# A change to a kernel

A Trainium2 kernel in Tile. Each change is traced through the code before it is run; then its result is given, and at the end why.

## The inputs

From the reference program:

~~~python
D_MODEL = 1024
BATCH = 1
SEQ = 128
DEPTH = 1
DEC_BATCH = 1
DEC_SEQ = 1024
PAST_LEN = 128
GRID_W = 64
POOL_GROUPS = 4
POOL_GROUP_WIDTH = 128
POOL_WIDTH = POOL_GROUPS * POOL_GROUP_WIDTH
POOL_WINDOWS = (2, 4, 8, 16)
LRU_WIDTH = D_MODEL
LRU_HEADS = 16
LRU_HEAD_DIM = LRU_WIDTH // LRU_HEADS
CONV_WIDTH = 4
CONV_LEFT = 2
LRU_C = 8.0
N_EXPERTS = 16
EXPERT_FF = 2048
CAPACITY_FACTOR = 2
N_MOD = 6
IN_WIDTH = POOL_WIDTH + LRU_WIDTH + 2 * D_MODEL
EPS = 1e-6
kernel_name = 'hybrid_pool_rglru_ecmoe_diffusion_step'
_drawn_inputs = setup_inputs
def setup_inputs(seed: int = 0) -> dict:
    key = jax.random.key(seed)
    ks = jax.random.split(key, 32)
    f32 = jnp.float32
    D, P, R, H, Dh, E, F = D_MODEL, POOL_WIDTH, LRU_WIDTH, LRU_HEADS, LRU_HEAD_DIM, N_EXPERTS, EXPERT_FF
    def nrm(k, shape, s):
        return jax.random.normal(k, shape, f32) * s
    a0 = jax.random.uniform(ks[19], (DEPTH, 2, R), f32, 0.9, 0.999)
    return {
        'x_prompt': nrm(ks[0], (BATCH, SEQ, D), 1.0),
        'x_sample': nrm(ks[1], (DEC_BATCH, DEC_SEQ, D), 1.0),
        'state_lru': nrm(ks[2], (DEC_BATCH, DEPTH, 2, R), 0.5),
        'c': nrm(ks[3], (DEC_BATCH, D), 1.0),
        'c_ctx': nrm(ks[4], (D,), 1.0),
        'norm1_g': 1.0 + nrm(ks[5], (DEPTH, D), 0.02),
        'norm2_g': 1.0 + nrm(ks[6], (DEPTH, D), 0.02),
        'final_g': 1.0 + nrm(ks[7], (D,), 0.02),
        'w_mod': nrm(ks[8], (DEPTH, D, N_MOD * D), 0.5 * D ** -0.5),
        'b_mod': nrm(ks[9], (DEPTH, N_MOD * D), 0.02),
        'w_in': nrm(ks[10], (DEPTH, D, IN_WIDTH), D ** -0.5),
        'pool_w': nrm(ks[11], (DEPTH, POOL_GROUPS, POOL_GROUP_WIDTH, POOL_GROUP_WIDTH), POOL_GROUP_WIDTH ** -0.5),
        'pool_scale': 1.0 + nrm(ks[12], (DEPTH, P), 0.02),
        'conv_w': nrm(ks[13], (DEPTH, CONV_WIDTH, R), CONV_WIDTH ** -0.5),
        'conv_b': nrm(ks[14], (DEPTH, R), 0.02),
        'lru_wr': nrm(ks[15], (DEPTH, 2, H, Dh, Dh), Dh ** -0.5),
        'lru_br': nrm(ks[16], (DEPTH, 2, R), 0.02),
        'lru_wi': nrm(ks[17], (DEPTH, 2, H, Dh, Dh), Dh ** -0.5),
        'lru_bi': nrm(ks[18], (DEPTH, 2, R), 0.02),
        'lru_lambda': jnp.log(a0) - jnp.log1p(-a0),
        'w_br_pool': nrm(ks[20], (DEPTH, P, D), P ** -0.5),
        'w_br_lru': nrm(ks[21], (DEPTH, R, D), R ** -0.5),
        'w_out': nrm(ks[22], (DEPTH, D, D), D ** -0.5),
        'router_w': nrm(ks[23], (DEPTH, D, E), D ** -0.5),
        'exp_w1': nrm(ks[24], (DEPTH, E, D, F), D ** -0.5),
        'exp_w3': nrm(ks[25], (DEPTH, E, D, F), D ** -0.5),
        'exp_w2': nrm(ks[26], (DEPTH, E, F, D), F ** -0.5),
    }
def setup_inputs(seed=0):
    import zlib
    import numpy as np
    out = dict(_drawn_inputs(seed))
    spreads = {}
    factors = {'state_lru': 6.698,
     'norm1_g': 3.91,
     'norm2_g': 8.0,
     'final_g': 7.812,
     'pool_scale': 8.0,
     'lru_br': 8.0,
     'lru_bi': 7.358,
     'conv_b': 3.486}
    for name, (base, spread) in spreads.items():
        noise = np.random.default_rng([zlib.crc32(name.encode()), seed]).standard_normal(out[name].shape)
        drawn = base * np.exp(spread * noise) if base else spread * noise
        out[name] = jnp.asarray(drawn.astype(out[name].dtype))
    for name, factor in factors.items():
        out[name] = (out[name] * factor).astype(out[name].dtype)
    return out
~~~

## The kernel

This version passes the check below. Parts that the changes do not touch are left out, as marked.

~~~python
from contextlib import ExitStack
import concourse.bass as bass
import concourse.tile as tile
from concourse import mybir
from concourse._compat import with_exitstack
from concourse.masks import make_identity
F32 = mybir.dt.float32
F32R = mybir.dt.float32r
BF16 = mybir.dt.bfloat16
I32 = mybir.dt.int32
U32 = mybir.dt.uint32
AF = mybir.ActivationFunctionType
OP = mybir.AluOpType
AX = mybir.AxisListType
PSUM = bass.MemoryType.PSUM
DRAM = bass.MemoryType.DRAM
P = 128
D = 1024
KD = D // P
SP = 128
SL = 1024
T = SP + SL
NT = T // P
CH = 384
NCH = T // CH
PW = 512
KP = PW // P
E = 16
# ... lines 29 to 32 left out
S = CAP + PCAP
EPS = 1e-6
LW = 1161
LT = 1158
LL = 130
GW = 64
WINDOWS = (2, 4, 8, 16)
@with_exitstack
def hybrid_step_kernel(ctx: ExitStack, tc: tile.TileContext, x_prompt, x_sample, state_lru, c, c_ctx,
                       norm1_g, norm2_g, final_g, w_mod, b_mod, w_in, pool_w, pool_scale, conv_w, conv_b,
                       lru_wr, lru_br, lru_wi, lru_bi, lru_lambda, w_br_pool, w_br_lru, w_out, router_w,
                       exp_w1, exp_w3, exp_w2, y_prompt, y_sample, new_state):
    nc = tc.nc
    V, A, G, PE, SY = nc.vector, nc.scalar, nc.gpsimd, nc.tensor, nc.sync
    def x_rows(i):
        return x_prompt[0] if i == 0 else x_sample[0, (i - 1) * P:i * P, :]
    const = ctx.enter_context(tc.tile_pool(name="const", bufs=1))
    dram = ctx.enter_context(tc.tile_pool(name="dram", bufs=1, space=DRAM))
    tpp = ctx.enter_context(tc.tile_pool(name="tpp", bufs=2, space=PSUM))
# ... lines 52 to 58 stand in the diff
    hn_d = dram.tile([T, D], F32, name="hn_d")
    x3_d = dram.tile([SL, D], F32, name="x3_d")
    wstk = ExitStack()
    wp = wstk.enter_context(tc.tile_pool(name="wp", bufs=3, side="right"))
    p1 = ExitStack()
    big = p1.enter_context(tc.tile_pool(name="big", bufs=1))
    pst = ExitStack()
    ini = pst.enter_context(tc.tile_pool(name="ini", bufs=1))
    par_a = ini.tile([P, P], F32, name="par_a")
    par_b = ini.tile([P, P], F32, name="par_b")
# ... lines 69 to 79 stand in the diff
    for nm, ap, n in (("state", state_lru, 16), ("bm", b_mod, 48), ("ps", pool_scale, 4)):
        IB[nm] = ofs
        A.dma_start(par_b[ofs:ofs + n], flat(ap, n))
        ofs += n
    n_b = ofs
    ident = const.tile([P, P], F32, name="ident")
    make_identity(nc, ident)
    col_a = const.tile([P, P], F32, name="col_a")
    col_b = const.tile([P, P], F32, name="col_b")
    tpa = tp_tile()
    PE.transpose(tpa[:, :n_a], par_a[:n_a], ident[:n_a, :n_a])
    A.copy(col_a[:, :n_a], tpa[:, :n_a])
    tpb = tp_tile()
    PE.transpose(tpb[:, :n_b], par_b[:n_b], ident[:n_b, :n_b])
    V.tensor_copy(col_b[:, :n_b], tpb[:, :n_b])
    def ca(nm, j):
        return col_a[:, IA[nm] + j:IA[nm] + j + 1]
    def cb(nm, j):
        return col_b[:, IB[nm] + j:IB[nm] + j + 1]
    sil = const.tile([P, 2, KD], F32, name="sil")
    A.activation(sil[:, 0, :], col_a[:, IA["ctx"]:IA["ctx"] + KD], AF.Silu)
# ... lines 101 to 103 left out
    cond = const.tile([P, KD, P], F32R, name="cond")
# ... lines 105 to 117 left out
    def softplus():
        A.activation(l_a, lamc, AF.Abs)
        A.activation(l_e, l_a, AF.Exp, scale=-1.0)
        V.tensor_scalar(l_z, l_e, 2.0, None, op0=OP.add)
        V.reciprocal(l_z, l_z)
        V.tensor_tensor(l_z, l_e, l_z, op=OP.mult)
        V.tensor_tensor(l_q, l_z, l_z, op=OP.mult)
        V.tensor_scalar(l_a, l_q, 1.0 / 17.0, 1.0 / 15.0, op0=OP.mult, op1=OP.add)
        for n in (13, 11, 9, 7, 5, 3, 1):
            V.tensor_tensor(l_a, l_a, l_q, op=OP.mult)
            V.tensor_scalar(l_a, l_a, 1.0 / n, None, op0=OP.add)
        V.tensor_tensor(l_a, l_a, l_z, op=OP.mult)
        V.tensor_scalar(l_e, lamc, -1.0, 0.0, op0=OP.mult, op1=OP.max)
        V.scalar_tensor_tensor(l_a, l_a, 2.0, l_e, op0=OP.mult, op1=OP.add)
        V.tensor_scalar(pk, l_a, 8.0, None, op0=OP.mult)
        V.tensor_scalar(nk, l_a, -8.0, None, op0=OP.mult)
    def rms(ss, tag, n):
        v = const.tile([P, n], F32, name=f"rv_{tag}")
        r = const.tile([P, n], F32, name=f"rr_{tag}")
        q = const.tile([P, n], F32, name=f"rq_{tag}")
        def go(s):
            V.tensor_scalar(v[:, s], ss[:, s], 1.0 / D, EPS, op0=OP.mult, op1=OP.add)
            A.activation(r[:, s], v[:, s], AF.Sqrt)
            V.reciprocal(q[:, s], r[:, s])
            V.tensor_tensor(q[:, s], q[:, s], v[:, s], op=OP.mult)
            V.tensor_tensor(q[:, s], q[:, s], r[:, s], op=OP.add)
            V.tensor_scalar(q[:, s], q[:, s], 0.5, None, op0=OP.mult)
            V.reciprocal(r[:, s], q[:, s])
# ... lines 146 to 152 stand in the diff
    ss2 = const.tile([P, NT], F32, name="ss2")
    ss3 = const.tile([P, NT], F32, name="ss3")
# ... lines 155 to 162 stand in the diff
        return acc.tile([P, 3, 512], F32, name="a3")
    def split(raw):
        hi = wp.tile([P, 1024], F32R, name="hi")
        lo = wp.tile([P, 1024], F32R, name="lo")
        sh = list(raw.shape[1:])
        h, l = hi, lo
        if len(sh) == 2:
            h = hi[:, :sh[0] * sh[1]].rearrange("p (a b) -> p a b", a=sh[0])
            l = lo[:, :sh[0] * sh[1]].rearrange("p (a b) -> p a b", a=sh[0])
        A.copy(h, raw)
        V.tensor_tensor(l, raw, h.bitcast(F32), op=OP.subtract)
        return h, l
    def raw_tile():
        return wp.tile([P, 1024], F32, name="raw", bufs=4)
    def mm3(out, whi, wlo, xhi, xlo, first, last):
        PE.matmul(out, whi, xhi, start=first, stop=False)
        PE.matmul(out, whi, xlo, start=False, stop=False)
        PE.matmul(out, wlo, xhi, start=False, stop=last)
    hn_hi = big.tile([P, KD, T], F32R, name="hn_hi", tag="H1")
    hn_lo = big.tile([P, KD, T], F32R, name="hn_lo", tag="H2")
# ... lines 183 to 281 stand in the diff
    for a, b in ((0, 2), (LL, LL + 2), (1156, LW)):
        G.memset(vpad[:, a:b], 0.0)
    graw = lp.tile([P, 4, P], F32, name="graw")
    G.memset(graw, 0.0)
    LR = {}
# ... lines 287 to 298 stand in the diff
            V.scalar_tensor_tensor(vc, vpad[:, o:o + LT], ca("cw", 8 * k + j), vc, op0=OP.mult, op1=OP.add)
        vhi = lp.tile([P, LT], F32R, name="vhi")
        vlo = lp.tile([P, LT], F32R, name="vlo")
        V.tensor_copy(vhi, vc)
        G.tensor_tensor(vlo, vc, vhi.bitcast(F32), op=OP.subtract)
        ghi = lp.tile([P, 4, P], F32R, name="ghi")
        glo = lp.tile([P, 4, P], F32R, name="glo")
        V.tensor_copy(ghi, graw)
        V.tensor_tensor(glo, graw, ghi.bitcast(F32), op=OP.subtract)
        if j + 1 < KD:
            load_gates(j + 1)
        LR[j] = (vc, vhi, vlo, ghi, glo)
    def gates(j):
        vc, vhi, vlo, ghi, glo = LR[j]
        gt = []
        for m in range(4):
            a3 = acc_tile()
            for ch in range(3):
                cs = slice(ch * 386, (ch + 1) * 386)
                mm3(a3[:, ch, :386], ghi[:, m, :], glo[:, m, :], vhi[:, cs], vlo[:, cs], True, True)
            r = lp.tile([P, LT], F32, name="gate", bufs=4)
            A.activation(r.rearrange("p (a b) -> p a b", a=3), a3[:, :, :386], AF.Sigmoid,
                         bias=ca("br" if m < 2 else "bi", 8 * (m % 2) + j))
            gt.append(r)
        tt = []
        for z in range(2):
            t = lp.tile([P, LT], F32, name="lt", bufs=2)
            A.activation(t, gt[z], AF.Tanh, scale=pk[:, 8 * z + j:8 * z + j + 1])
            tt.append(t)
        for z in range(2):
# ... lines 329 to 335 stand in the diff
            A.activation(tt[z], tt[z], AF.Sqrt)
            V.tensor_tensor(gt[2 + z], gt[2 + z], tt[z], op=OP.mult)
        for z in range(2):
            for n, (a, b) in enumerate(((0, SP), (LL, LL + SL))):
                init = 0.0 if n == 0 else cb("state", 8 * z + j)
                o, aa, uu = (t[:, a:b] for t in (tt[z], gt[z], gt[2 + z]))
                if z:
                    o, aa, uu = o[:, ::-1], aa[:, ::-1], uu[:, ::-1]
# ... lines 344 to 358 stand in the diff
        pp = pool_sb["pool"] = ppk.enter_context(tc.tile_pool(name="pp", bufs=1))
        pool_sb["pad"] = ppad = pp.tile([P, PADT], F32, name="ppad")
        G.memset(ppad, 0.0)
        pool_sb["icl"] = icl = pp.tile([P, 4, GW], F32, name="icl")
        pool_sb["icp"] = icp = pp.tile([P, 4, P], F32, name="icp")
        for g, w in enumerate(WINDOWS):
            for t, n in ((icl, GW), (icp, P)):
                G.memset(t[:, g, :], 1.0 / w)
                for q in range(w // 2):
# ... lines 368 to 375 stand in the diff
        V.tensor_tensor(pwl, pwr, pwh.bitcast(F32), op=OP.subtract)
    def pool_evac(g, a3):
        pp, ppad = pool_sb["pool"], pool_sb["pad"]
        lat = ppad[:, :PADL].rearrange("p (r c) -> p r c", c=80)[:, :, 8:8 + GW]
        pro = ppad[:, PADL + 8:PADL + 8 + SP]
        A.copy(pro, a3[:, 0, :SP])
        A.copy(lat[:, 0:4], a3[:, 0, SP:CH].rearrange("p (r c) -> p r c", c=GW))
        for q in range(2):
            A.copy(lat[:, 4 + 6 * q:10 + 6 * q], a3[:, 1 + q, :CH].rearrange("p (r c) -> p r c", c=GW))
        cur, a, b = ppad, 0, PADT
        bufs = [pp.tile([P, PADT], F32, name=f"pw{i}") for i in range(2)]
        for n in range(g + 1):
            nx = bufs[n % 2]
            l, r = (1, 0) if n == 0 else (1 << (n - 1), 1 << (n - 1))
            V.tensor_tensor(nx[:, a + l:b - r], cur[:, a:b - r - l], cur[:, a + l + r:b], op=OP.add)
            cur, a, b = nx, a + l, b - r
        pl = bufs[(g + 1) % 2][:, :T]
        cl = cur[:, :PADL].rearrange("p (r c) -> p r c", c=80)[:, :, 8:8 + GW]
        cp = cur[:, PADL + 8:PADL + 8 + SP]
        pll = pl[:, SP:].rearrange("p (r c) -> p r c", c=GW)
        icb = pool_sb["icl"][:, g, None, :].to_broadcast([P, 16, GW])
        V.tensor_tensor(pll, cl, icb, op=OP.mult)
# ... lines 398 to 407 stand in the diff
        a3 = acc_tile()
        for ch in range(NCH):
            cs = slice(ch * CH, (ch + 1) * CH)
            mm3(a3[:, ch, :CH], pool_sb["pwh"][:, g, :], pool_sb["pwl"][:, g, :], ph[:, cs], plo[:, cs], True, True)
# ... lines 412 to 425 stand in the diff
            hi, lo = w[h]
            for k in range(4):
# ... lines 428 to 436 stand in the diff
            V.scalar_tensor_tensor(modcol[:, 2 + z, :], modc[:, 2, z, :8], 1.0, col_a[:, IA["n2"]:IA["n2"] + KD],
                                   op0=OP.add, op1=OP.mult)
            V.tensor_copy(modcol[:, 4 + z, :], modc[:, 1, z, 8:])
# ... lines 440 to 551 stand in the diff
            A.copy(mg_hi[:, j, :], g)
# ... lines 553 to 564 stand in the diff
    wo_lo = big.tile([P, KD, D], F32R, name="wo_lo", tag="H1")
    wos = []
    for k in range(4):
        wos.append(raw_tile())
        SY.dma_start(wos[k], w_out[0, k * P:(k + 1) * P, :])
    for k in range(KD):
        for h in range(2):
            hs = slice(h * 512, (h + 1) * 512)
            A.copy(wo_hi[:, k, hs], wos[k][:, hs])
            (G if k % 4 == 3 else V).tensor_tensor(wo_lo[:, k, hs], wos[k][:, hs], wo_hi[:, k, hs].bitcast(F32),
                                                   op=OP.subtract)
# ... lines 576 to 589 stand in the diff
    def load_mrows(z):
        mrows[z] = (tk.tile([P, D], F32, name="s2r", bufs=1), tk.tile([P, D], F32, name="t2r", bufs=1))
        SY.dma_start(mrows[z][0], row(2 + z))
        SY.dma_start(mrows[z][1], row(4 + z))
    for z in range(2):
        SY.dma_start(g1r[z], row(z))
    load_mrows(0)
    x2s = {}
    def project(i, h):
# ... lines 599 to 605 stand in the diff
        for k in range(KD):
            mm3_t(ps, mg_hi[:, k, ts], mg_lo[:, k, ts], wo_hi[:, k, hs], wo_lo[:, k, hs], k == 0, k == KD - 1)
        tmp = tk.tile([P, 512], F32, name="tmp", bufs=1)
        V.tensor_tensor(tmp, ps, g1r[z][:, hs], op=OP.mult)
        V.tensor_tensor(x2s[i][:, hs], x2s[i][:, hs], tmp, op=OP.add)
    def mm3_t(out, xhi, xlo, whi, wlo, first, last):
        PE.matmul(out, xhi, whi, start=first, stop=False)
        PE.matmul(out, xlo, whi, start=False, stop=False)
        PE.matmul(out, xhi, wlo, start=False, stop=last)
    hns = {}
    def norm2(i):
        z = 1 if i else 0
        x2 = x2s[i]
        hn = tk.tile([P, D], F32, name="hn", bufs=2)
        A.activation(hn, x2, AF.Square, accum_out=ss2[:, i:i + 1])
        go2(slice(i, i + 1))
        V.scalar_tensor_tensor(hn, x2, rs2[:, i:i + 1], mrows[z][0], op0=OP.mult, op1=OP.mult)
        V.tensor_tensor(hn, hn, mrows[z][1], op=OP.add)
# ... lines 624 to 629 left out
    def router(i):
# ... lines 631 to 638 left out
        for k in range(KD):
            PE.matmul(t[:E, :P], rw[:, k, :], ht[:, k, :], start=k == 0, stop=k == KD - 1)
        lt = tk.tile([E, P], F32, name="lt2")
        A.copy(lt, t[:E, :P])
        t = tp_tile()
        PE.transpose(t[:, :E], lt, ident[:E, :E])
        A.copy(lg[:, i, :], t[:, :E])
    steps = [(0, 0), (1, 0)]
    for i in range(NT):
        steps.append((i, 1))
        if i + 2 < NT:
            steps.append((i + 2, 0))
    done = []
    for i, h in steps:
        project(i, h)
        if h == 1:
            if done:
                router(done.pop())
            norm2(i)
            done.append(i)
# ... lines 659 to 664 stand in the diff
    V.tensor_reduce(mx, lg, axis=AX.X, op=OP.max)
    V.tensor_tensor(lg, lg, mx[:, :, None].to_broadcast([P, NT, E]), op=OP.subtract)
    A.activation(lg, lg, AF.Exp)
    V.tensor_reduce(mx, lg, axis=AX.X, op=OP.add)
    V.reciprocal(mx, mx)
    V.tensor_tensor(lg, lg, mx[:, :, None].to_broadcast([P, NT, E]), op=OP.mult)
    for g in range(3):
        t = tp_tile()
        for q in range(3):
            PE.transpose(t[:E, q * P:(q + 1) * P], lg[:, 3 * g + q, :], ident)
        A.copy(aff[:, g * CH:(g + 1) * CH], t[:E, :CH])
    pval = sm.tile([E, PCAP], F32, name="pval")
    pidx = sm.tile([E, PCAP], U32, name="pidx")
    pixf = sm.tile([E, PCAP], F32, name="pixf")
    lval = sm.tile([E, CAP], F32, name="lval")
    lidx = sm.tile([E, CAP], U32, name="lidx")
    lixf = sm.tile([E, CAP], F32, name="lixf")
    def choose(a, val, idx, n):
        for r in range(n // 8):
            s = slice(8 * r, 8 * r + 8)
# ... lines 685 to 710 left out
    ep = pe.enter_context(tc.tile_pool(name="ep", bufs=1, reuse_waits="tile"))
# ... lines 712 to 725 left out
    RB, HB = 3, 6
    raw, hl = {}, {}
    def load_chunk(n):
        if n < NC:
            r = ep.tile([P, 4, 512], F32, name="raw", bufs=RB)
            SY.dma_start(r, chunks[n].rearrange("(k p) f -> p k f", p=P))
            raw[n] = r
    def split_chunk(n):
# ... lines 734 to 736 left out
        hi = ep.tile([P, 4, 512], F32R, name="hi", bufs=HB)
        lo = ep.tile([P, 4, 512], BF16, name="lo", bufs=HB)
# ... lines 739 to 743 left out
    def x_fetch(src, idx, tag="xg"):
        xg = ep.tile([P, D], F32, name="xg", tag=tag, bufs=2 if tag == "rows" else 1)
        G.indirect_dma_start(out=xg, out_offset=None, in_=src,
                             in_offset=bass.IndirectOffsetOnAxis(ap=idx, axis=0))
# ... lines 748 to 755 left out
    def x_cols(e, xg):
        if e % 8 == 0:
            pg = x_fetch(hn_d[:, :], pgi[:, e // 8:e // 8 + 1], "rows")
            xp = ep.tile([P, KD, P], F32, name="xp")
# ... lines 760 to 765 left out
        x2 = ep.tile([P, KD, 2 * S], F32R, name="x2", bufs=2)
# ... lines 767 to 772 left out
    G.iota(iot, pattern=[[1, P]], base=0, channel_multiplier=0, allow_small_or_imprecise_dtypes=True)
# ... lines 774 to 797 left out
        G.indirect_dma_start(out=x3_d[:, :], out_offset=bass.IndirectOffsetOnAxis(ap=lgi[:, e:e + 1], axis=0),
                             in_=rows, in_offset=None, compute_op=OP.add)
# ... lines 800 to 821 left out
    X = {0: x_cols(0, x_fetch(hn_d[:, :], lgn[:, 0:1]))}
# ... lines 823 to 826 left out
    for e in range(E):
        x2, xb = X.pop(e)
# ... lines 829 to 878 left out
    A.dma_start(fg, bass.AP(tensor=final_g.tensor, offset=final_g.offset, ap=[[0, P], [1, D]]))
# ... lines 880 to 883 left out
            x3 = ep.tile([P, 4, 512], F32, name="raw", bufs=RB).rearrange("p a b -> p (a b)")[:, :D]
            SY.dma_start(x3, x3_d[(i - 1) * P:i * P, :])
        o = ep.tile([P, D], F32, name="rows", bufs=2)
        A.activation(o, x3, AF.Square, accum_out=ss3[:, i:i + 1])
# ... lines 888 to 895 left out
def kernel(**inputs):
# ... lines 897 to 903 left out
    for name in _INS:
        a = _np.ascontiguousarray(inputs[name])
        arrays[f"in_{name}_dram"] = a
        args.append(nc.dram_tensor(f"in_{name}_dram", a.shape, _mybir.dt.from_np(a.dtype), kind="ExternalInput").ap())
    for i, (shape, dtype) in enumerate(_OUTS):
        dt = _mybir.dt.from_np(_np.dtype(dtype))
        args.append(nc.dram_tensor(f"out_{i}_dram", shape, dt, kind="ExternalOutput").ap())
# ... lines 911 to 914 left out
~~~

## The check

Each version is built for the chip and then run in the instruction-level simulator with its race detector on. The run must end, and the outputs must be finite and agree with the reference within bounds. A version can fail by a data race, a semaphore race, a deadlock, NaN or inf, wrong values, a read of memory that it has not written, or a refusal by the build. The simulator fills memory that was never written with NaN and refuses most reads of bytes that still belong to an earlier tile. Tile gives a tile its slot at its first write; tiles of one tag take their slots in the order in which the code first writes them, while other ready work may be reordered; a deadlock over slots is found when the kernel is built.

## Change 1, to the kernel above

~~~diff
--- before.py
+++ after.py
@@ -52,7 +52,8 @@
     ctx.enter_context(tc.manual_schedule())
     def tp_tile():
         return tpp.tile([P, 512], F32, name="tp")
-    y_d = dram.tile([KD, P, T], F32, name="y_d")
+    yh_d = dram.tile([KD, P, T], F32R, name="yh_d")
+    yl_d = dram.tile([KD, P, T], F32R, name="yl_d")
     m_d = dram.tile([KD, P, T], F32, name="m_d")
     g2_d = dram.tile([KD, P, T], F32, name="g2_d")
     rows_d = dram.tile([8, D], F32, name="rows_d")
@@ -69,11 +70,11 @@
     def flat(ap, n):
         return bass.AP(tensor=ap.tensor, offset=ap.offset, ap=[[P, n], [1, P]])
     IA, ofs = {}, 0
-    for q, (nm, ap, n) in enumerate((("c", c, 8), ("ctx", c_ctx, 8), ("n1", norm1_g, 8), ("n2", norm2_g, 8),
+    for nm, ap, n in (("c", c, 8), ("ctx", c_ctx, 8), ("n1", norm1_g, 8), ("n2", norm2_g, 8),
                                      ("cw", conv_w, 32), ("cb", conv_b, 8), ("br", lru_br, 16),
-                                     ("bi", lru_bi, 16), ("lam", lru_lambda, 16))):
+                                     ("bi", lru_bi, 16), ("lam", lru_lambda, 16)):
         IA[nm] = ofs
-        (A if q % 2 else SY).dma_start(par_a[ofs:ofs + n], flat(ap, n))
+        A.dma_start(par_a[ofs:ofs + n], flat(ap, n))
         ofs += n
     n_a = ofs
     IB, ofs = {}, 0
@@ -146,7 +147,6 @@
         return r, go
     modc = const.tile([P, 3, 2, 16], F32, name="modc")
     s1 = const.tile([P, 2, KD], F32, name="s1")
-    s2c = const.tile([P, 2, KD], F32, name="s2c")
     modcol = const.tile([P, 8, KD], F32, name="modcol")
     st_c = const.tile([P, 2, KD], F32, name="st_c")
     ss1 = const.tile([P, NT], F32, name="ss1")
@@ -155,8 +155,6 @@
     rs1, go1 = rms(ss1, "a", NT)
     rs2, go2 = rms(ss2, "b", NT)
     rs3, go3 = rms(ss3, "c", NT)
-    rw = const.tile([P, KD, E], F32, name="rw")
-    lg = const.tile([P, NT, E], F32, name="lg")
     pa = ExitStack()
     acc = pa.enter_context(tc.tile_pool(name="acc", bufs=2, space=PSUM))
     def acc_tile():
@@ -183,99 +181,149 @@
     wm = w_mod[0]
     pmod = ExitStack()
     mrp = pmod.enter_context(tc.tile_pool(name="mrp", bufs=1, side="right"))
-    mrow = mrp.tile([4, 2048], F32, name="mrow")
-    mflat = mrp.tile([64, P], F32, name="mflat")
-    def mod_cols(g):
-        for r in range(4):
-            SY.dma_start(mflat[r * 16:(r + 1) * 16], mrow[r:r + 1].rearrange("o (a b) -> o a b", a=16))
+    def mod_cols(g, a0, na, mrow):
         t = tp_tile()
-        PE.transpose(t[:, :64], mflat, ident[:64, :64])
-        lo = const.tile([P, 32], F32, name=f"mlo{g}")
-        A.copy(lo, t[:, 32:64])
-        V.tensor_tensor(lo, t[:, :32], lo, op=OP.add)
-        for z in range(2):
-            V.tensor_tensor(modc[:, g, z, :], lo[:, z * 16:(z + 1) * 16],
-                            col_b[:, IB["bm"] + g * 16:IB["bm"] + (g + 1) * 16], op=OP.add)
-    with ExitStack() as p0:
-        xp = p0.enter_context(tc.tile_pool(name="xp", bufs=4))
-        xtp = p0.enter_context(tc.tile_pool(name="xtp", bufs=1))
-        xt = xtp.tile([P, KD, T], F32, name="xt")
-        xts = {}
-        def load_x(i):
-            xi = xp.tile([P, D], F32, name="xi")
-            SY.dma_start(xi, x_rows(i))
-            xts[i] = xi
-        wraw = {}
-        def load_wm(q):
-            r = raw_tile()
-            SY.dma_start(r, wm[(q // 2) * P:(q // 2 + 1) * P, (q % 2) * 1024:(q % 2 + 1) * 1024])
-            wraw[q] = r
-        for i in range(4):
-            load_x(i)
-        for q in range(4):
-            load_wm(q)
-        junk = xtp.tile([P, D], F32, name="junk")
-        for i in range(NT):
-            A.activation(junk, xts[i], AF.Square, accum_out=ss1[:, i:i + 1])
-            go1(slice(i, i + 1))
-            V.tensor_scalar(xts[i], xts[i], rs1[:, i:i + 1], None, op0=OP.mult)
+        for a in range(na):
+            PE.transpose(t[:, 4 * a:4 * a + 4], mrow[:, a * P:(a + 1) * P], ident[:4, :4])
+        tv = t[:, :4 * na].rearrange("p (a r) -> p a r", r=4)
+        bm = col_b[:, IB["bm"] + g * 16 + a0:IB["bm"] + g * 16 + a0 + na]
+        mtmp = mrp.tile([P, na, 2], F32, name="mtmp", bufs=2)
+        V.tensor_tensor(mtmp, tv[:, :, 0:2], bm[:, :, None].to_broadcast([P, na, 2]), op=OP.add)
+        V.tensor_tensor(modc[:, g, :, a0:a0 + na].rearrange("p z a -> p a z"), tv[:, :, 2:4], mtmp, op=OP.add)
+    seq = []
+    for j in range(8):
+        seq += [("v", j), ("g2", j)]
+    seq += [("g1", 0)] + [("p", j) for j in range(4)] + [("g1", 1), ("bp", 0), ("bp", 1)]
+    for j in range(2, 8):
+        seq += [("g1", j), ("bp", j)]
+    seq += [("bl", j) for j in range(8)]
+    full = []
+    n = 0
+    for jb in seq:
+        if jb[0] != "v" and jb[0] != "g2" and n < 16:
+            full.append(("m", n))
+            n += 1
+        full.append(jb)
+    seq = [("v", 0), ("v", 1), ("g2", 0), ("g2", 1)] + full[4:]
+    first = {"v": 512, "p": 0, "g1": 1536, "g2": 2560, "bp": 0, "bl": 0}
+    need = []
+    for i, (kind, j) in enumerate(seq):
+        if kind == "m":
             for h in range(2):
-                t = tp_tile()
-                for k in range(4):
-                    PE.transpose(t[:, k * P:(k + 1) * P], xts[i][:, (4 * h + k) * P:(4 * h + k + 1) * P], ident)
-                dst = xt[:, 4 * h:4 * h + 4, i * P:(i + 1) * P]
-                src = t.rearrange("p (a b) -> p a b", a=4)
-                if h:
-                    V.tensor_copy(dst, src)
-                else:
-                    A.copy(dst, src)
-            if i + 4 < NT:
-                load_x(i + 4)
-        mp = [acc_tile(), acc_tile()]
+                need.append((i, wm[h * 512:(h + 1) * 512, 2048 + j * 256:2048 + (j + 1) * 256], 4, 256, h))
+        else:
+            w = w_br_pool[0] if kind == "bp" else w_br_lru[0] if kind == "bl" else w_in[0]
+            c0 = first[kind] + j * P
+            need.append((i, w[:, c0:c0 + P], KP if kind == "bp" else KD, P, 0))
+    raws, spl = {}, {}
+    issued = [0]
+    def issue(n):
+        while issued[0] < min(n, len(need)):
+            i, w, kt, nc_, h = need[issued[0]]
+            v = raw_tile()[:, :kt * nc_].rearrange("p (k f) -> p k f", k=kt)
+            SY.dma_start(v, w.rearrange("(k p) f -> p k f", p=P))
+            raws[i, h] = v
+            issued[0] += 1
+    def do_split(i):
+        if seq[i][0] == "m":
+            spl[seq[i]] = [split(raws.pop((i, h))) for h in range(2)]
+        else:
+            spl[seq[i]] = split(raws.pop((i, 0)))
+    def dense_chunk(a3, w, kt, xh, xl, ch):
+        hi, lo = w
+        cs = slice(ch * CH, (ch + 1) * CH)
+        for k in range(kt):
+            mm3(a3[:, ch, :CH], hi[:, k, :], lo[:, k, :], xh[:, k, cs], xl[:, k, cs], k == 0, k == kt - 1)
+    def dense(w, kt, xh, xl):
+        a3 = acc_tile()
+        for ch in range(NCH):
+            dense_chunk(a3, w, kt, xh, xl, ch)
+        return a3
+    p0 = ExitStack()
+    xsp = p0.enter_context(tc.tile_pool(name="xsp", bufs=1))
+    xs = xsp.tile([P, NT, D], F32, name="xs")
+    junk = xsp.tile([P, D], F32, name="junk")
+    wraw = []
+    def load_wm(q):
+        r = xsp.tile([P, 1024], F32, name="wraw", bufs=7)
+        SY.dma_start(r, wm[(q // 2) * P:(q // 2 + 1) * P, (q % 2) * 1024:(q % 2 + 1) * 1024])
+        wraw.append(r)
+    def load_x(i):
+        SY.dma_start(xs[:, i, :], x_rows(i))
+    for q in range(7):
+        load_wm(q)
+    mp = [acc_tile(), acc_tile()]
+    for q in range(2 * KD):
+        k, h = divmod(q, 2)
+        hi, lo = split(wraw[q])
+        if q + 7 < 2 * KD:
+            load_wm(q + 7)
+        for n in range(2):
+            ch = 2 * h + n
+            o = mp[ch // 3][:, ch % 3, :]
+            PE.matmul(o, cond[:, k, :], hi[:, n * 512:(n + 1) * 512], start=k == 0, stop=False)
+            PE.matmul(o, cond[:, k, :], lo[:, n * 512:(n + 1) * 512], start=False, stop=k == KD - 1)
+        if q == 9:
+            for i in range(3):
+                load_x(i)
+            issue(2)
+            for i in range(3, NT):
+                load_x(i)
+    def norm1(g):
+        gs = slice(3 * g, 3 * g + 3)
+        for i in range(3 * g, 3 * g + 3):
+            A.activation(junk, xs[:, i, :], AF.Square, accum_out=ss1[:, i:i + 1])
+        go1(gs)
+        for i in range(3 * g, 3 * g + 3):
+            V.tensor_scalar(xs[:, i, :], xs[:, i, :], rs1[:, i:i + 1], None, op0=OP.mult)
+    def hn_chunk(ch):
+        cs = slice(ch * CH, (ch + 1) * CH)
         for k in range(KD):
-            for h in range(2):
-                hi, lo = split(wraw[2 * k + h])
-                if 2 * k + h + 4 < 2 * KD:
-                    load_wm(2 * k + h + 4)
-                for n in range(2):
-                    ch = 2 * h + n
-                    o = mp[ch // 3][:, ch % 3, :]
-                    PE.matmul(o, cond[:, k, :], hi[:, n * 512:(n + 1) * 512], start=k == 0, stop=False)
-                    PE.matmul(o, cond[:, k, :], lo[:, n * 512:(n + 1) * 512], start=False, stop=k == KD - 1)
-        A.copy(mrow[:, :1536].rearrange("p (a b) -> p a b", a=3), mp[0][:4])
-        V.tensor_copy(mrow[:, 1536:], mp[1][:4, 0, :])
-        mod_cols(0)
-        softplus()
-        for z in range(2):
-            V.scalar_tensor_tensor(s1[:, z, :], modc[:, 0, z, 8:], 1.0, col_a[:, IA["n1"]:IA["n1"] + KD],
-                                   op0=OP.add, op1=OP.mult)
-        for ch in range(NCH):
-            cs = slice(ch * CH, (ch + 1) * CH)
-            for k in range(KD):
-                segs = [(0, SP, 0), (SP, CH, 1)] if ch == 0 else [(ch * CH, (ch + 1) * CH, 1)]
-                for a, b, z in segs:
-                    V.tensor_scalar(xt[:, k, a:b], xt[:, k, a:b], s1[:, z, k:k + 1], modc[:, 0, z, k:k + 1],
-                                    op0=OP.mult, op1=OP.add)
-                A.copy(hn_hi[:, k, cs], xt[:, k, cs])
-                (G if k % 3 == 2 else V).tensor_tensor(hn_lo[:, k, cs], xt[:, k, cs],
-                                                       hn_hi[:, k, cs].bitcast(F32), op=OP.subtract)
+            t = tp_tile()
+            for q in range(3):
+                PE.transpose(t[:, q * P:(q + 1) * P], xs[:, 3 * ch + q, k * P:(k + 1) * P], ident)
+            f = xsp.tile([P, CH], F32, name="hf", bufs=3)
+            for a, b, z in ([(0, SP, 0), (SP, CH, 1)] if ch == 0 else [(0, CH, 1)]):
+                sc, bi = s1[:, z, k:k + 1], modc[:, 0, z, k:k + 1]
+                A.activation(hn_hi[:, k, ch * CH + a:ch * CH + b], t[:, a:b], AF.Identity, bias=bi, scale=sc)
+                V.tensor_scalar(f[:, a:b], t[:, a:b], sc, bi, op0=OP.mult, op1=OP.add)
+            (G if k % 3 == 2 else V).tensor_tensor(hn_lo[:, k, cs], f, hn_hi[:, k, cs].bitcast(F32), op=OP.subtract)
+    mrow = xsp.tile([4, 2048], F32, name="mrow")
+    for n in range(4):
+        src = mp[n // 3][:4, n % 3, :]
+        if n % 2:
+            V.tensor_copy(mrow[:, n * 512:(n + 1) * 512], src)
+        else:
+            A.copy(mrow[:, n * 512:(n + 1) * 512], src)
+    mod_cols(0, 0, 16, mrow)
+    for z in range(2):
+        V.scalar_tensor_tensor(s1[:, z, :], modc[:, 0, z, 8:], 1.0, col_a[:, IA["n1"]:IA["n1"] + KD],
+                               op0=OP.add, op1=OP.mult)
+    norm1(0)
+    do_split(0)
+    do_split(1)
+    hn_chunk(0)
+    norm1(1)
+    va = [acc_tile(), acc_tile()]
+    def dense_v(j, ch):
+        dense_chunk(va[j], spl["v", j], KD, hn_hi, hn_lo, ch)
+    dense_v(0, 0)
+    hn_chunk(1)
+    norm1(2)
+    dense_v(1, 0)
+    dense_v(0, 1)
+    hn_chunk(2)
+    issue(5)
+    dense_v(1, 1)
+    dense_v(0, 2)
+    dense_v(1, 2)
+    spl.pop(("v", 0))
+    spl.pop(("v", 1))
+    softplus()
+    p0.close()
     pst.close()
-    win = w_in[0]
-    sw = {}
-    def load_cols(w, kt, c0, n, key):
-        r = raw_tile()
-        v = r[:, :kt * n].rearrange("p (k f) -> p k f", k=kt)
-        SY.dma_start(v, w[:, c0:c0 + n].rearrange("(k p) f -> p k f", p=P))
-        sw[key] = v
-    units = []
-    for j in range(8):
-        units.append(("v", j, 512 + j * P))
-    for j in range(4):
-        units.append(("p", j, j * P))
-    for j in range(8):
-        units.append(("g1", j, 1536 + j * P))
-    for j in range(8):
-        units.append(("g2", j, 2560 + j * P))
+    psg = ExitStack()
+    sgp = psg.enter_context(tc.tile_pool(name="sgp", bufs=3))
     lw = ExitStack()
     lp = lw.enter_context(tc.tile_pool(name="lp", bufs=1))
     vpad = lp.tile([P, LW], F32, name="vpad")
@@ -287,12 +335,13 @@
     def load_gates(j):
         for m, w in enumerate((lru_wr, lru_wi)):
             for h in range(2):
-                SY.dma_start(graw[h * 64:(h + 1) * 64, 2 * m:2 * m + 2, h * 64:(h + 1) * 64],
+                G.dma_start(graw[h * 64:(h + 1) * 64, 2 * m:2 * m + 2, h * 64:(h + 1) * 64],
                              w[0, :, 2 * j + h].rearrange("z d e -> d z e"))
-    def conv(j, a3):
+    def v_evac(a3):
         A.copy(vpad[:, 2:2 + SP], a3[:, 0, :SP])
         A.copy(vpad[:, 132:132 + 256], a3[:, 0, SP:CH])
         A.copy(vpad[:, 388:388 + 768].rearrange("p (a b) -> p a b", a=2), a3[:, 1:3, :CH])
+    def conv(j):
         vc = lp.tile([P, LT], F32, name="vc", bufs=2)
         V.tensor_scalar(vc, vpad[:, 2:2 + LT], ca("cw", 16 + j), ca("cb", j), op0=OP.mult, op1=OP.add)
         for k, o in ((0, 0), (1, 1), (3, 3)):
@@ -329,7 +378,7 @@
             A.activation(gt[z], gt[z], AF.Exp, scale=nk[:, 8 * z + j:8 * z + j + 1])
             G.tensor_tensor(gt[2 + z], gt[2 + z], vc, op=OP.mult)
         for z in range(2):
-            q = lp.tile([P, LT], F32, name="lq")
+            q = lp.tile([P, LT], F32, name="lq", bufs=1)
             G.tensor_tensor(q, gt[z], gt[z], op=OP.mult)
             V.scalar_tensor_tensor(tt[z], q, 1.0, tt[z], op0=OP.add, op1=OP.mult)
         for z in range(2):
@@ -344,15 +393,23 @@
                 V.tensor_tensor_scan(o, aa, uu, init, op0=OP.mult, op1=OP.add)
         V.tensor_copy(st_c[:, 0, j:j + 1], tt[0][:, SP - 1:SP])
         V.tensor_copy(st_c[:, 1, j:j + 1], tt[1][:, 0:1])
+        yh = lp.tile([P, T], F32R, name="yh", tag="lq", bufs=1)
+        yl = lp.tile([P, T], F32R, name="yl", tag="gate", bufs=4)
         for a, b, o in ((0, SP, 0), (LL, LL + SL, SP)):
+            n = b - a
             V.tensor_tensor(tt[0][:, a:b], tt[0][:, a:b], tt[1][:, a:b], op=OP.add)
-            SY.dma_start(y_d[j, :, o:o + b - a], tt[0][:, a:b])
+            V.tensor_copy(yh[:, o:o + n], tt[0][:, a:b])
+            G.tensor_tensor(yl[:, o:o + n], tt[0][:, a:b], yh[:, o:o + n].bitcast(F32), op=OP.subtract)
+        G.dma_start(yh_d[j], yh)
+        G.dma_start(yl_d[j], yl)
     ppk = ExitStack()
+    pdp = ExitStack()
+    pyh = ExitStack()
     PADL = 16 * 80
     PADT = PADL + 144
     pool_sb = {}
     def pool_setup():
-        dp = p1.enter_context(tc.tile_pool(name="dp", bufs=1))
+        dp = pdp.enter_context(tc.tile_pool(name="dp", bufs=1))
         pool_sb["dp"] = dp
         yp = dp.tile([P, 2, KP, T], F32R, name="yp", tag="D")
         pool_sb["yh"], pool_sb["yl"] = yp[:, 0], yp[:, 1]
@@ -368,8 +425,8 @@
                     G.memset(t[:, g, q:q + 1], 1.0 / (q + w // 2))
                 for q in range(n - w // 2 + 1, n):
                     G.memset(t[:, g, q:q + 1], 1.0 / (n - q + w // 2))
-        pwr = pp.tile([P, 4, P], F32, name="pwr")
-        SY.dma_start(pwr, pool_w[0].rearrange("g c d -> c g d"))
+        pwr = pp.tile([P, 4, P], F32, name="pwr", tag="ph")
+        G.dma_start(pwr, pool_w[0].rearrange("g c d -> c g d"))
         pool_sb["pwh"] = pwh = pp.tile([P, 4, P], F32R, name="pwh")
         pool_sb["pwl"] = pwl = pp.tile([P, 4, P], F32R, name="pwl")
         V.tensor_copy(pwh, pwr)
@@ -398,10 +455,10 @@
         V.tensor_tensor(pll, pll, lat, op=OP.subtract)
         V.tensor_tensor(pl[:, :SP], cp, pool_sb["icp"][:, g, :], op=OP.mult)
         V.tensor_tensor(pl[:, :SP], pl[:, :SP], pro, op=OP.subtract)
-        ph = pp.tile([P, T], F32R, name="ph")
+        ph = pp.tile([P, T], F32R, name="ph", tag="ph")
         plo = pp.tile([P, T], F32R, name="plo")
         V.tensor_copy(ph, pl)
-        G.tensor_tensor(plo, pl, ph.bitcast(F32), op=OP.subtract)
+        V.tensor_tensor(plo, pl, ph.bitcast(F32), op=OP.subtract)
         pool_sb[g] = (pl, ph, plo)
     def pool_mm(g):
         pl, ph, plo = pool_sb[g]
@@ -412,14 +469,6 @@
         A.activation(pl.rearrange("p (a b) -> p a b", a=3), a3[:, :, :CH], AF.Copy, scale=cb("ps", g))
         V.tensor_copy(pool_sb["yh"][:, g, :], pl)
         G.tensor_tensor(pool_sb["yl"][:, g, :], pl, pool_sb["yh"][:, g, :].bitcast(F32), op=OP.subtract)
-    def dense(w, kt, xh, xl):
-        hi, lo = w
-        a3 = acc_tile()
-        for ch in range(NCH):
-            cs = slice(ch * CH, (ch + 1) * CH)
-            for k in range(kt):
-                mm3(a3[:, ch, :CH], hi[:, k, :], lo[:, k, :], xh[:, k, cs], xl[:, k, cs], k == 0, k == kt - 1)
-        return a3
     def mod_block(q, w):
         t = tp_tile()
         for h in range(2):
@@ -428,9 +477,9 @@
                 kk = 4 * h + k
                 PE.matmul(t[:, :256], cond[:, kk, :], hi[:, k, :], start=kk == 0, stop=False)
                 PE.matmul(t[:, :256], cond[:, kk, :], lo[:, k, :], start=False, stop=kk == KD - 1)
-        A.copy(mrow[:, (q % 8) * 256:(q % 8 + 1) * 256], t[:4, :256])
-        if q % 8 == 7:
-            mod_cols(1 + q // 8)
+        mrow = mrp.tile([4, 256], F32, name="mrow", bufs=2)
+        A.copy(mrow, t[:4, :256])
+        return lambda: mod_cols(1 + q // 8, 2 * (q % 8), 2, mrow)
     def mod_rows():
         for z in range(2):
             V.tensor_copy(modcol[:, z, :], modc[:, 1, z, :8])
@@ -440,112 +489,93 @@
             V.tensor_copy(modcol[:, 6 + z, :], modc[:, 2, z, 8:])
         t = tp_tile()
         PE.transpose(t[:64, :P], modcol.rearrange("p a b -> p (a b)"), ident)
-        mr = mrp.tile([64, P], F32, name="mr")
+        mr = mrp.tile([64, P], F32, name="mr", bufs=1)
         A.copy(mr, t[:64, :P])
         SY.dma_start(rows_d.rearrange("r (j q) -> (r j) q", q=P), mr)
-    seq = [("v", j) for j in range(8)] + [("p", j) for j in range(4)]
-    for j in range(8):
-        seq += [("g1", j), ("bp", j)]
-    seq += [("g2", j) for j in range(8)] + [("bl", j) for j in range(8)]
-    full = []
-    n = 0
-    for i, jb in enumerate(seq):
-        full.append(jb)
-        if i >= 8 and n < 16:
-            full.append(("m", n))
-            n += 1
-    seq = full
-    first = {"v": 512, "p": 0, "g1": 1536, "g2": 2560, "bp": 0, "bl": 0}
-    need = []
-    for i, (kind, j) in enumerate(seq):
-        if kind == "m":
-            for h in range(2):
-                need.append((i, wm[h * 512:(h + 1) * 512, 2048 + j * 256:2048 + (j + 1) * 256], 4, 256, h))
-        else:
-            w = w_br_pool[0] if kind == "bp" else w_br_lru[0] if kind == "bl" else w_in[0]
-            c0 = first[kind] + j * P
-            need.append((i, w[:, c0:c0 + P], KP if kind == "bp" else KD, P, 0))
-    raws, spl = {}, {}
-    issued = [0]
-    def issue(n):
-        while issued[0] < min(n, len(need)):
-            i, w, kt, nc_, h = need[issued[0]]
-            v = raw_tile()[:, :kt * nc_].rearrange("p (k f) -> p k f", k=kt)
-            SY.dma_start(v, w.rearrange("(k p) f -> p k f", p=P))
-            raws[i, h] = v
-            issued[0] += 1
-    def do_split(i):
-        if seq[i][0] == "m":
-            spl[seq[i]] = [split(raws.pop((i, h))) for h in range(2)]
-        else:
-            spl[seq[i]] = split(raws.pop((i, 0)))
     def gate_evac(a3):
-        g = pool_sb["sg"].tile([P, T], F32, name="sg", bufs=3)
+        g = sgp.tile([P, T], F32, name="sg")
         A.activation(g.rearrange("p (a b) -> p a b", a=3), a3[:, :, :CH], AF.Sigmoid)
         return g
     g1s = {}
-    psg = ExitStack()
     late = []
     load_gates(0)
-    issue(3)
-    do_split(0)
-    for i, (kind, j) in enumerate(seq):
-        issue(sum(1 for q in need if q[0] <= i + 1))
+    for j in range(2):
+        do_split(2 + j)
+        v_evac(va[j])
+        conv(j)
+        a3 = dense(spl.pop(("g2", j)), KD, hn_hi, hn_lo)
+        gates(j)
+        A.dma_start(g2_d[j], gate_evac(a3))
+    for i in range(4, len(seq)):
+        kind, j = seq[i]
+        issue(sum(1 for q in need if q[0] <= i))
+        if i == 4:
+            do_split(i)
         if i + 1 < len(seq):
+            issue(sum(1 for q in need if q[0] <= i + 1))
             do_split(i + 1)
-        issue(sum(1 for q in need if q[0] <= i + 1) + 4)
+        issue(sum(1 for q in need if q[0] <= i + 1) + 3)
         if kind == "bl" and j == 0:
-            pool_sb["yhp"] = psg.enter_context(tc.tile_pool(name="yhp", bufs=1, reuse_waits="tile"))
-            y_hi = pool_sb["yhp"].tile([P, KD, T], F32R, name="y_hi")
             y_lo = big.tile([P, KD, T], F32R, name="y_lo", tag="H1")
-            for k in range(KD):
-                yt = pool_sb["sg"].tile([P, T], F32, name="sg", bufs=3)
-                SY.dma_start(yt, y_d[k])
-                A.copy(y_hi[:, k, :], yt)
-                (G if k % 3 == 2 else V).tensor_tensor(y_lo[:, k, :], yt, y_hi[:, k, :].bitcast(F32), op=OP.subtract)
+            for ch in range(NCH):
+                cs = slice(ch * CH, (ch + 1) * CH)
+                G.dma_start(y_lo[:, :, cs], yl_d[:, :, cs].rearrange("k p t -> p k t"))
             mg_hi = pool_sb["dp"].tile([P, KD, T], F32R, name="mg_hi", tag="D")
             mg_lo = big.tile([P, KD, T], F32R, name="mg_lo", tag="H2")
         if kind == "m":
-            mod_block(j, spl.pop((kind, j)))
+            late.append(mod_block(j, spl.pop((kind, j))))
             if j == 15:
-                mod_rows()
-                pmod.close()
+                late.append(mod_rows)
             continue
         w = spl.pop((kind, j))
         if kind == "bp":
             a3 = dense(w, KP, pool_sb["yh"], pool_sb["yl"])
         elif kind == "bl":
-            a3 = dense(w, KD, y_hi, y_lo)
+            a3 = acc_tile()
+            hi, lo = w
+            for ch in range(NCH):
+                cs = slice(ch * CH, (ch + 1) * CH)
+                for k in range(KD):
+                    PE.matmul(a3[:, ch, :CH], hi[:, k, :], y_hi[:, k, cs], start=k == 0, stop=False)
+                    PE.matmul(a3[:, ch, :CH], lo[:, k, :], y_hi[:, k, cs], start=False, stop=False)
+            for ch in range(NCH):
+                cs = slice(ch * CH, (ch + 1) * CH)
+                for k in range(KD):
+                    PE.matmul(a3[:, ch, :CH], hi[:, k, :], y_lo[:, k, cs], start=False, stop=k == KD - 1)
         else:
             a3 = dense(w, KD, hn_hi, hn_lo)
         for f in late:
             f()
         late = []
         if kind == "v":
-            conv(j, a3)
-            late = [lambda j=j: gates(j)]
+            v_evac(a3)
+            conv(j)
         elif kind == "p":
             if j == 0:
                 lw.close()
                 pool_setup()
             pool_evac(j, a3)
-            late = [lambda j=j: pool_mm(j)]
+            late.append(lambda j=j: pool_mm(j))
         elif kind == "g1":
-            if j == 0:
+            g1s[j] = gate_evac(a3)
+            if j == 3:
                 ppk.close()
-                pool_sb["sg"] = psg.enter_context(tc.tile_pool(name="sgp", bufs=3))
-            g1s[j] = gate_evac(a3)
+                yhp = pyh.enter_context(tc.tile_pool(name="yhp", bufs=1, reuse_waits="tile"))
+                y_hi = yhp.tile([P, KD, T], F32R, name="y_hi")
+                for k in range(KD):
+                    G.dma_start(y_hi[:, k, :], yh_d[k])
         elif kind == "g2":
-            SY.dma_start(g2_d[j], gate_evac(a3))
+            A.dma_start(g2_d[j], gate_evac(a3))
+            gates(j)
         elif kind == "bp":
             gv = g1s[j].rearrange("p (a b) -> p a b", a=3)
             V.tensor_tensor(gv, gv, a3[:, :, :CH], op=OP.mult)
-            SY.dma_start(m_d[j], g1s.pop(j))
+            G.dma_start(m_d[j], g1s.pop(j))
         else:
-            g = pool_sb["sg"].tile([P, T], F32, name="sg", bufs=3)
-            m = pool_sb["sg"].tile([P, T], F32, name="sg", bufs=3)
-            SY.dma_start(g, g2_d[j])
-            SY.dma_start(m, m_d[j])
+            g = sgp.tile([P, T], F32, name="sg")
+            m = sgp.tile([P, T], F32, name="sg")
+            G.dma_start(g, g2_d[j])
+            G.dma_start(m, m_d[j])
             gv = g.rearrange("p (a b) -> p a b", a=3)
             V.tensor_tensor(gv, gv, a3[:, :, :CH], op=OP.mult)
             V.tensor_tensor(g, g, m, op=OP.add)
@@ -553,12 +583,12 @@
             V.tensor_tensor(mg_lo[:, j, :], g, mg_hi[:, j, :].bitcast(F32), op=OP.subtract)
     t = tp_tile()
     PE.transpose(t[:16, :P], st_c.rearrange("p a b -> p (a b)"), ident)
-    sto = pool_sb["sg"].tile([P, T], F32, name="sg", bufs=3)[:16, :P]
+    sto = sgp.tile([P, T], F32, name="sg")[:16, :P]
     A.copy(sto, t[:16, :P])
     SY.dma_start(new_state.rearrange("a b z (j q) -> (a b z j) q", q=P), sto)
-    psg.close()
+    pyh.close()
     pa.close()
-    wop = p1.enter_context(tc.tile_pool(name="wop", bufs=1, reuse_waits="tile"))
+    wop = pyh.enter_context(tc.tile_pool(name="wop", bufs=1, reuse_waits="tile"))
     pw = ExitStack()
     acc2 = pw.enter_context(tc.tile_pool(name="acc2", bufs=6, space=PSUM))
     wo_hi = wop.tile([P, KD, D], F32R, name="wo_hi")
@@ -576,14 +606,17 @@
         if k + 4 < KD:
             wos.append(raw_tile())
             SY.dma_start(wos[k + 4], w_out[0, (k + 4) * P:(k + 5) * P, :])
+    pmod.close()
     wstk.close()
     route = ctx.enter_context(tc.tile_pool(name="route", bufs=1, side="right"))
     x2p = route.tile([P, D], F32, name="x2p")
+    lg = route.tile([P, NT, E], F32, name="lg")
     aff = route.tile([E, T], F32, name="aff")
     ptk = ExitStack()
     tk = ptk.enter_context(tc.tile_pool(name="tk", bufs=2, side="right", reuse_waits="tile"))
     def row(r):
         return bass.AP(tensor=rows_d.tensor, offset=rows_d.offset + r * D, ap=[[0, P], [1, D]])
+    rw = tk.tile([P, KD, E], F32, name="rw", bufs=1)
     SY.dma_start(rw, router_w[0].rearrange("(k p) e -> p k e", p=P))
     g1r = [tk.tile([P, D], F32, name=f"g1r{z}", bufs=1) for z in range(2)]
     mrows = {}
@@ -599,7 +632,7 @@
         z = 1 if i else 0
         hs = slice(h * 512, (h + 1) * 512)
         if h == 0:
-            x2s[i] = x2p if i == 0 else tk.tile([P, D], F32, name="x2", bufs=4)
+            x2s[i] = x2p if i == 0 else sgp.tile([P, T], F32, name="sg")[:, :D]
             SY.dma_start(x2s[i], x_rows(i))
         ps = acc2.tile([P, 512], F32, name="a2")
         ts = slice(i * P, (i + 1) * P)
@@ -659,6 +692,9 @@
     router(done.pop())
     ptk.close()
     pw.close()
+    pyh.close()
+    pdp.close()
+    psg.close()
     p1.close()
     sm = ctx.enter_context(tc.tile_pool(name="sm", bufs=1, side="right"))
     mx = sm.tile([P, NT], F32, name="mx")
~~~

### Trace

1. The hunks in order.
 - `y_d` becomes `yh_d`/`yl_d` in F32R.
 - Parameter loads all move to the A queue.
 - `s2c`, `rw` and `lg` leave `const`; `rw` goes to `tk`, `lg` to `route`.
 - The modulation and norm1 prologue is rewritten around pool `xsp`. `mod_cols` now transposes `mrow` directly, and `va` holds two accumulators.
 - `sgp` opens before `lp`. Gate loads move to G, and `conv` splits into `v_evac` plus `conv`.
 - `yh`/`yl` use tags `lq`/`gate` and go out on G.
 - `pwr` shares tag `ph`. `dense` moves up. `mod_block` returns a deferred `mod_cols`.
 - The main loop starts at `seq[4]` after a two-trip preloop. `y_hi` loads at `g1` 3, and `bl` is split into a hi and a lo pass.
 - `wop` uses `pyh`, `x2` uses tag `sg`, and closes are added.

2. Job order. `full` begins v0, g2 0, v1, g2 1, v2, so `full[4:]` begins at v2. `seq` is v0, v1, g2 0, g2 1, v2, g2 2 and so on, and no job is lost or repeated. An "m" precedes each of the first 16 jobs that are neither v nor g2, so at most one deferred `mod_cols` waits at a time. Its `mrow` and `q` are locals of `mod_block`, so the lambda binds correctly; `mod_rows` is appended after block 15.

3. `mod_cols` operands. `PE.transpose(t[:, 4 * a:4 * a + 4], mrow[...], ident[:4, :4])` turns [4,128] into [128,4], 64 columns at most. The first add takes `tv` from PSUM and `bm` from SBUF; the second takes `tv` and `mtmp`. That is one PSUM tensor input per VectorE instruction, which the Trainium skill's PSUM page allows. Rows 0:2 and 2:4 match the former split of `t[:, :32]` and `t[:, 32:64]`.

4. Raw and split slots. `issue(2)` loads v0 and v1; `issue(5)` adds g2 0, g2 1 and v2, the fifth raw reusing v0's slot after its split. `hi`/`lo` have three slots: v0, v1, then g2 0. g2 1 takes v0's slot, whose last matmul was `dense_v(0, 2)`, issued earlier. This closes.

5. PSUM in the prologue. `acc` has `bufs=2`, each tile [P,3,512] F32, so 3 banks each, 6 in all; with `tpp` at 2 banks all 8 are used. `mp` takes both slots. Its readers are the four copies into `mrow`, all before `va = [acc_tile(), acc_tile()]` is first written. `dense_v(0, 0)` then takes one slot and `dense_v(1, 0)` the other. Both tiles are full after `dense_v(1, 2)`, and neither is read until `v_evac(va[j])` in the preloop.

6. Preloop, trip j=0. `v_evac(va[0])` reads `va[0]` and frees slot 0. `conv(0)` reads `vpad`. `a3 = dense(spl.pop(("g2", 0)), ...)` takes slot 0. Slot 1 still holds `va[1]`, read only in trip j=1. Next comes `gates(0)`, whose first act is `a3 = acc_tile()` followed by `mm3(a3[:, ch, :386], ...)`. Which slot can that take? Slot 0 is freed by `gate_evac(a3)`, written on the following line, `A.dma_start(g2_d[j], gate_evac(a3))`. Slot 1 is freed by `v_evac(va[1])`, written later still. Three accumulators are wanted from two slots.

7. Could the releasing work run earlier? Both releases are ScalarE instructions: the Sigmoid in `gate_evac` and the copies in `v_evac`. In program order they stand behind the Sigmoid of `gates(0)`, `A.activation(r.rearrange(...), a3[:, :, :386], ...)`, which needs the gate matmuls, which need a slot. The Trainium skill's PSUM page states that the ScalarE queue is strict FIFO, so in written order the cycle is closed: PE waits for A's evacuation, and A's evacuation stands behind A's wait for PE. As data, both evacuations are ready: `sg` has free slots, and `vpad` waits only for `conv(0)`. A scheduler that moves ready work could lift them. The kernel runs under `ctx.enter_context(tc.manual_schedule())`, whose name indicates the written order is kept; its definition is not printed.

8. Comparison with the other sites. In the removed loop, `late` gates ran while a single `a3` was held, leaving one slot for the four gate tiles in turn. In the new main loop, `kind == "g2"` writes `gate_evac(a3)` before `gates(j)`, and v was evacuated a job earlier. Trip j=1 of the preloop holds only its g2 tile. So j=0 is the only place that needs three slots.

9. Gate outputs. `yh` takes tag `lq` after both `q` tiles are read; `yl` takes the oldest `gate` slot, `gt[0]`, after its scan. T=1152 fits inside LT=1158. `G.dma_start(yh_d[j], yh)` has an F32R destination, which the Trainium skill's DMA page counts as a cast that needs SWDGE; G supplies it. The loads of `y_hi` and `y_lo` are also on G.

10. Pool nesting. Left side: `big`, `ini`, `xsp` closed in reverse; then `sgp`, `lp`; `lp` closed before `dp`, `pp`; `pp` closed before `yhp`; `yhp` closed before `wop`; final closes `pyh`, `pdp`, `psg`, `p1`. Right side: `pmod` before `wstk`. All are last in, first out.

11. Space while `yhp` is open: big 73728, sgp 13824, dp 36864, yhp 36864, wp 40960, together 202240 bytes. Against about 208 KiB (212992) this leaves 10752. `mrp` needs 256+2048+512=2816. The visible `const` tiles come to roughly 7.3 KB: `cond` 4096, `ident` 512, the two `col` tiles 1024, `modc` 384, and small tiles. The total sits a few hundred bytes below the limit. Some `const` lines are left out, so no overflow follows. The prologue sum is 73728+40960+82432+1792=198912, which is looser.

12. Tail. `bl` starts each bank at `k == 0` of the hi pass and stops in the lo pass; three chunks sit in three banks, so no start clears another chunk's bits. `x2` in three `sg` slots has two or three tiles live, since `project(i + 2, 0)` precedes `norm2(i + 1)`. The omitted part of `norm2` is not guessed at.

13. Weighing. The first and only structural fault is trip j=0: `va[1]`, the g2 tile and a gate tile compete for two slots, with both evacuations written after the gates. In kept order it is certain, and met at build as a deadlock over slots. The remaining doubt is whether ready ScalarE work may be moved ahead; a narrow space margin is a lesser risk. The forecast is a deadlock.

Verdict before the run: it deadlocks (chance of passing: 23 in 100).

### Result

The version deadlocked.

~~~text
DeadlockException: Deadlock detected!
Tile raw_1190 (needed by I-1191, InstDMACopy from kernel.py::224) is waiting for a slot of tag 'raw' (without tag= or offset=, a tile's tag is its name) of pool 'wp' (bufs=4); all of that tag's slots are held by raw_1182, raw_1188, raw_694, raw_696.
Tile a3_911 (needed by I-912, InstMatmult from kernel.py::176) is waiting for a slot of tag 'a3' (without tag= or offset=, a tile's tag is its name) of pool 'acc' (bufs=2); all of that tag's slots are held by a3_478, a3_838.
If the tiles on a line above must be live at the same time, raise bufs= for their tag or give some of them another tag.
  line 947, in kernel: with _tile.TileContext(nc) as tc:
~~~

## Trying a fix

Step 6 found this fault. Its numbers fit `a3_911` as the first gate tile, refused because `va[1]` (likely `a3_478`) and the g2 tile (likely `a3_838`) fill tag `a3`. The `raw_1190` wait follows, since `do_split(3)` in trip j=1 cannot run. `gate_evac` must precede `gates(j)`.

~~~diff
--- before.py
+++ after.py
@@ -505,6 +505,6 @@
         conv(j)
         a3 = dense(spl.pop(("g2", j)), KD, hn_hi, hn_lo)
+        A.dma_start(g2_d[j], gate_evac(a3))
         gates(j)
-        A.dma_start(g2_d[j], gate_evac(a3))
     for i in range(4, len(seq)):
         kind, j = seq[i]
~~~

In trip j=0 the Sigmoid now frees the g2 tile's slot, and the four gate tiles take it in turn while `va[1]` keeps the other. Trip j=1 frees `va[1]` first, so its `do_split(3)` releases the raw slot. The main loop already uses this order and never holds more than two accumulators. The swap adds no tile or byte. What remains is a fault behind the deadlock, chiefly the narrow SBUF total or an omitted line. Chance of passing: 85 in 100.

The patched version passed the check.

The run confirms that the swap alone breaks the cycle; the patched version was not run on a chip. One sentence of the try has an order wrong: in trip j=1 `do_split(2 + j)` is written before `v_evac(va[j])`, so the raw slot does not come free because `va[1]` was freed. It comes free because `gates(0)` can now finish, after which ScalarE reaches the copies of that split. It cures the fault by freeing the g2 slot before the gates ask, with no extra order beyond that.

## Why change 1 failed

The deciding rule is that a tile's slot comes free only after its last reader, so with two slots the last reader of one of the two tiles must be able to run without waiting for work that needs the third. Here both readers stood on ScalarE behind the Sigmoid of `gates(0)`, which needed that third tile. The build's message shows the two held slots, and the patch, which changes only the order, shows that the order was at fault. Before the change no accumulator was held across jobs: deferred `late` gates ran with one job accumulator live, leaving a slot.

On a chip. The build stops while the instructions are being ordered, so no program exists and nothing reaches a chip.

The trace in hindsight. Steps 6 and 7 decided it, and the runs bear them out.

Step 12 holds as far as the printed lines go. Tile 0 is `x2p`, so `project(4, 0)` makes the fourth request on the three `sg` slots; it takes the slot of tile 1, and `norm2(1)` is already written by then. The patched version keeps these lines.

Step 7's doubt, whether ready ScalarE work would be lifted past the gates, is settled: the build did not do so. Step 11's sum rested on left-out `const` lines; the patched version, unchanged there, builds. Step 7 also read the scheduling mode from the name `manual_schedule`, whose definition is not printed.

To carry over. When a change alters how long tiles of a tag stay live, count the live tiles at each new request. If all slots are held, check that the last read which frees one does not stand, on its in-order engine, behind work that waits for the new tile.
